# A change to a kernel

A Trainium2 kernel in Tile. Each change is traced through the code before it is run; then its result is given, and at the end why.

## The inputs

From the reference program:

~~~python
D_MODEL = 1024
BATCH = 1
SEQ = 4096
DEPTH = 1
CHUNK = 64
Q_BLOCK = 128
D_MIX = D_MODEL
W_ATTN = D_MIX // 2
W_RWKV = D_MIX - W_ATTN
ATTN_HEAD_DIM = 64
ATTN_HEADS = W_ATTN // (2 * ATTN_HEAD_DIM)
RWKV_HEAD_DIM = 64
RWKV_HEADS = W_RWKV // RWKV_HEAD_DIM
DECAY_LORA = max(32, int(round(1.8 * D_MODEL ** 0.5 / 32)) * 32)
AAA_LORA = max(32, int(round(1.8 * D_MODEL ** 0.5 / 32)) * 32)
RMS_EPS = 1e-6
SUBLN_EPS = 1e-5
GN_EPS = 1e-5 * RWKV_HEAD_DIM
SPLITS = (W_ATTN, W_ATTN, W_ATTN, W_ATTN,
          W_RWKV, W_RWKV, W_RWKV, DECAY_LORA, AAA_LORA, W_RWKV)
D_IN = sum(SPLITS)
SHIFT_WIDTH = 3 * W_RWKV + DECAY_LORA + AAA_LORA
kernel_name = "hymba_diffattn_rwkv7_chunk_causal"
_first_inputs = setup_inputs
_narrow_inputs = setup_inputs
~~~

The reference program's inputs, by name, type and shape:

~~~text
x: float32 [1, 4096, 1024]
norm_g: float32 [1, 1024]
w_in: float32 [1, 1024, 4224]
lambda_q1: float32 [1, 64]
lambda_k1: float32 [1, 64]
lambda_q2: float32 [1, 64]
lambda_k2: float32 [1, 64]
subln_g: float32 [1, 128]
shift_mu: float32 [1, 1664]
w0: float32 [1, 512]
w2: float32 [1, 64, 512]
a0: float32 [1, 512]
a2: float32 [1, 64, 512]
k_k: float32 [1, 512]
k_a: float32 [1, 512]
r_k: float32 [1, 8, 64]
ln_x_g: float32 [1, 512]
ln_x_b: float32 [1, 512]
w_out: float32 [1, 1024, 1024]
final_g: float32 [1024]
~~~

## The kernel

This version passes the check below. Parts that the changes do not touch are left out, as marked.

~~~python
import math
from contextlib import ExitStack
import concourse.bass as bass
import concourse.tile as tile
from concourse import mybir
from concourse.masks import make_identity
from concourse._compat import with_exitstack
F32 = mybir.dt.float32
F32R = mybir.dt.float32r
I32 = mybir.dt.int32
AF = mybir.ActivationFunctionType
ALU = mybir.AluOpType
AX = mybir.AxisListType
PSUM = bass.MemoryType.PSUM
DRAM = bass.MemoryType.DRAM
C_Q, C_K, C_V, C_GA, C_R, C_KB, C_VB, C_WA, C_GB = 0, 512, 1024, 1536, 2048, 2560, 3072, 3584, 3712
LAM_INIT = 0.8 - 0.6 * math.exp(-0.3 * 0)
NEG_HALF_E = -0.5 * math.exp(-0.5)
RMS_EPS = 1e-6
SUBLN_EPS = 1e-5
# ... lines 21 to 32 stand in the diff
def rr(ap):
    return ap.bitcast(F32R)
@with_exitstack
def hymba_kernel(
    ctx: ExitStack,
    tc: tile.TileContext,
    x, norm_g, w_in, lambda_q1, lambda_k1, lambda_q2, lambda_k2, subln_g, shift_mu,
    w0, w2, a0, a2, k_k, k_a, r_k, ln_x_g, ln_x_b, w_out, final_g,
    out,
    phases=(1, 2, 3),
    scratch=None,
):
    nc = tc.nc
    S, D = x.shape[1], x.shape[2]
    KD = D // 128
    NB = S // BT
    NU = S // 256
    x, out = x[0], out[0]
    w_in, w_out = w_in[0], w_out[0]
    cst = ctx.enter_context(tc.tile_pool(name="cst", bufs=1))
    dram = ctx.enter_context(tc.tile_pool(name="dram", bufs=1, space=DRAM))
    def scr(name, shape, dt=F32):
        if scratch is not None and name in scratch:
# ... lines 56 to 59 left out
    v_d = scr("v_d", [S, 512])
    ga_d = scr("ga_d", [S, 512])
    rb_d = scr("rb_d", [4, 128, S])
    kb_d = scr("kb_d", [4, 128, S])
    wa_d = scr("wa_d", [128, S])
    vb_d = scr("vb_d", [S + 1, 512])
    gb_d = scr("gb_d", [S, 512])
    mix_d = scr("mix_d", [S, D])
    ws_d = scr("ws_d", [17, 4, 128, 1024])
# ... lines 69 to 74 left out
    def rsqrt(dst, src, scale, eps):
        n = src.shape[-1]
        nc.gpsimd.tensor_scalar(dst, src, scale, eps, ALU.mult, ALU.add)
        nc.gpsimd.tensor_tensor(dst, dst, mhalf[: src.shape[0], :n], ALU.pow)
# ... lines 79 to 88 left out
def _phase1(ctx, tc, nc, e):
    x, w_in, norm_g, shift_mu = e["x"], e["w_in"], e["norm_g"], e["shift_mu"]
    S, D, KD, NB, NU = e["S"], e["D"], e["KD"], e["NB"], e["NU"]
    ident, rsqrt = e["ident"], e["rsqrt"]
    q_d, k_d, v_d, ga_d = e["q_d"], e["k_d"], e["v_d"], e["ga_d"]
    rb_d, kb_d, wa_d, vb_d, gb_d, mix_d = e["rb_d"], e["kb_d"], e["wa_d"], e["vb_d"], e["gb_d"], e["mix_d"]
    ws_d = e["ws_d"]
    NT = BT // 256
    rp = ctx.enter_context(tc.tile_pool(name="rp", bufs=1))
    rt2 = ctx.enter_context(tc.tile_pool(name="rt2", bufs=W["tb1"]))
    sml = ctx.enter_context(tc.tile_pool(name="sml", bufs=2))
    c1 = ctx.enter_context(tc.tile_pool(name="c1", bufs=1))
    xp = ctx.enter_context(tc.tile_pool(name="xp", bufs=1))
    xtp = ctx.enter_context(tc.tile_pool(name="xtp", bufs=1))
    wsp = ctx.enter_context(tc.tile_pool(name="wsp", bufs=W["wb"]))
    pop = ctx.enter_context(tc.tile_pool(name="pop", bufs=1))
    stg = ctx.enter_context(tc.tile_pool(name="stg", bufs=W["sb"]))
    ps_g = ctx.enter_context(tc.tile_pool(name="ps_g", bufs=3, space=PSUM))
    ps_c = ctx.enter_context(tc.tile_pool(name="ps_c", bufs=1, space=PSUM))
    ps_y = ctx.enter_context(tc.tile_pool(name="ps_y", bufs=1, space=PSUM))
    ps_j = ctx.enter_context(tc.tile_pool(name="ps_j", bufs=W["pj"], space=PSUM))
    def pair_cols(dst, src):
        for hf in range(2):
            nc.sync.dma_start(dst[64 * hf:64 * hf + 64], src[0, 256 * hf:256 * hf + 256].rearrange("(p f) -> f p", p=4))
    def stack_rows(dst, src):
        for hf in range(2):
            lo = 256 * (1 - hf)
            nc.sync.dma_start(dst[64 * hf:64 * hf + 64], src[:, lo:lo + 256].to_broadcast([64, 256]))
    bg = {}
    xh = xtp.tile([128, KD, BT], F32R, name="xh")
    xl = xtp.tile([128, KD, BT], F32R, name="xl")
    assert NT == 2
    xraw = {}
    def x_load(b, t):
# ... lines 123 to 129 stand in the diff
    def x_norm(b, t, junk=None):
        for xv in xraw[b, t]:
            ss = sml.tile([128, 2], F32, tag="ss", name="ss")
            for hf in range(2):
                jk = ps_g.tile([128, 512], F32, tag="pg", name="jk") if junk is None else junk
                nc.scalar.activation(jk, xv[:, 512 * hf:512 * hf + 512], AF.Square, accum_out=ss[:, hf:hf + 1])
            rs = sml.tile([128, 1], F32, tag="rs", name="rs")
            nc.vector.tensor_tensor(rs, ss[:, 0:1], ss[:, 1:2], ALU.add)
            rsqrt(rs, rs, 1.0 / D, RMS_EPS)
            nc.vector.tensor_scalar_mul(xv, xv, rs)
    def x_trans(b, t):
        xs = xraw.pop((b, t))
        ts = slice(256 * t, 256 * t + 256)
        for k2 in range(KD // 2):
            pt = ps_g.tile([128, 2, 256], F32, tag="pg", name="pt")
            for kk in range(2):
                k = 2 * k2 + kk
                for s in range(2):
                    nc.tensor.transpose(pt[:, kk, 128 * s:128 * s + 128], xs[s][:, 128 * k:128 * k + 128], ident)
            for kk in range(2):
                k = 2 * k2 + kk
# ... lines 151 to 240 stand in the diff
            nc.scalar.activation(o, po, AF.Copy, scale=om_f[:, gi:gi + 1])
            mu = mu_f[:, gi:gi + 1]
            nc.vector.scalar_tensor_tensor(o[:, 1:512], in0=po[:, 0:511], scalar=mu, in1=o[:, 1:512], op0=ALU.mult, op1=ALU.add)
            nc.vector.scalar_tensor_tensor(o[:, 0:1], in0=carry[:, gi:gi + 1], scalar=mu, in1=o[:, 0:1], op0=ALU.mult, op1=ALU.add)
            nc.vector.tensor_copy(carry[:, gi:gi + 1], po[:, 511:512])
            nc.sync.dma_start(dst[:, t0:t0 + 512], o)
        return f
    def ev_split(dst, h, t0):
        def f(po):
            a = stg.tile([128, 512], F32R, tag="st", name="sh")
            b = stg.tile([128, 512], F32R, tag="st", name="sl")
            nc.scalar.copy(a, po)
            nc.vector.tensor_tensor(b, po, fr(a), ALU.subtract)
# ... lines 254 to 321 stand in the diff
    HELD = min(NB, W["held"])
    for b in range(NB - HELD):
        order += [("r", b), ("a", b)]
# ... lines 325 to 340 stand in the diff
    UN = {}
    cdone, odone, bvd = [0], [0], [0]
    pre = {}
    def tmp(nm):
        return rt2.tile([128, 2, 256], F32, tag="tmp", name=nm)
    def load_rk(u, hp):
        t0 = 256 * u
        p2 = slice(2 * hp, 2 * hp + 2)
        rr_, kr = tmp("rr"), tmp("kr")
        nc.sync.dma_start(rr_, rb_d[p2, :, t0:t0 + 256].rearrange("j p t -> p j t"))
        nc.sync.dma_start(kr, kb_d[p2, :, t0:t0 + 256].rearrange("j p t -> p j t"))
        return rr_, kr
    def p_load(u):
        wa = sml.tile([128, 256], F32, tag="wa", name="wa", bufs=1)
        nc.sync.dma_start(wa, wa_d[:, 256 * u:256 * u + 256])
        pre[u] = (wa, load_rk(u, 0))
    p1done, gsdone = [0], [0]
    PU = {}
    def p1_unit(u):
        while odone[0] < 2 * (u - 2) or cdone[0] < 4 * (u - 1) or gsdone[0] < u:
            yield 1
        ARF = rp.tile([128, 4, 4, 2, 64], F32, tag="ARF", name="ARF", bufs=2)
        WC = sml.tile([128, 4, 4], F32, tag="WC", name="WC", bufs=3)
        BON = sml.tile([128, 4, 4], F32, tag="BON", name="BON", bufs=3)
        RN = sml.tile([128, 4, 4], F32, tag="RN", name="RN", bufs=3)
        rnv = RN.rearrange("p (a b) j -> p a b j", b=2)
        wa, nx = pre.pop(u)
# ... lines 368 to 371 left out
        for i in range(2):
            hi, lo = slice(64 * i, 64 * i + 64), slice(64 - 64 * i, 128 - 64 * i)
            nc.scalar.copy(wah[i][hi], wa[hi])
            nc.vector.tensor_tensor(wah[i][lo], wa[hi], fr(wah[i][hi]), ALU.subtract)
        yield W["a0"]
        for hp in range(2):
            p2 = slice(2 * hp, 2 * hp + 2)
            rv, kr = nx
            pw = ps_g.tile([128, 2, 256], F32, tag="pg", name="pw")
            pa = ps_g.tile([128, 2, 256], F32, tag="pg", name="pa")
            for j in range(2):
                for i, po in enumerate((pw, pa)):
                    nc.tensor.matmul(po[:, j], lrh[i][:, 2 * hp + j], wah[i], start=True, stop=False)
                    nc.tensor.matmul(po[:, j], lrl[i][:, 2 * hp + j], wah[i], start=False, stop=True)
            q2 = tmp("q2")
# ... lines 387 to 389 left out
            lw = tmp("lw")
            tha = tmp("tha")
            for j in range(2):
                nc.scalar.activation(lw[:, j], pw[:, j], AF.Tanh, scale=0.5, bias=w0h[:, 2 * hp + j:2 * hp + j + 1])
            pss = ps_g.tile([128, 2, 2, 2], F32, tag="pg", name="pss")
# ... lines 395 to 411 left out
            f = tmp("f")
# ... lines 413 to 415 left out
            ec = sml.tile([128, 8, 65], F32, tag="ec", name="ec", bufs=1)
# ... lines 417 to 428 left out
            nc.vector.tensor_tensor(arv[:, :, 1], v3(rv), ec[:, :, 1:65], ALU.mult)
            rk = rv
            nc.gpsimd.tensor_tensor(rk, rv, km, ALU.mult)
# ... lines 432 to 435 left out
            for hf in range(2):
                sl = slice(64 * hf, 64 * hf + 64)
                nc.vector.tensor_tensor(bkv[sl, :, 1 - hf], v3(km)[sl], v3(en)[sl], ALU.mult)
# ... lines 439 to 441 left out
            for hf in range(2):
                sl = slice(64 * hf, 64 * hf + 64)
                nc.vector.scalar_tensor_tensor(bkv[sl, :, hf], in0=v3(tha)[sl], scalar=-0.5, in1=v3(en)[sl], op0=ALU.mult, op1=ALU.mult)
            yield W["a8"]
            pbn = ps_g.tile([128, 2, 2, 2], F32, tag="pg", name="pbn")
# ... lines 447 to 451 left out
            yield W["ba"]
            bov = BON.rearrange("p (a b) j -> p a b j", b=2)
            for par in range(2):
                for hf in range(2):
                    nc.scalar.copy(bov[64 * hf:64 * hf + 64, :, par, p2], pbn[64 * par:64 * par + 64, :, :, 1 - hf])
            yield W["a9"]
        PU[u] = (ARF, WC, BON, RN, BKF)
    def p2_unit(u):
        while u not in PU:
            yield 1
        ARF, WC, BON, RN, BKF = PU.pop(u)
# ... lines 463 to 465 left out
        for c in range(4):
            while cdone[0] < 4 * u + c + 1 - W["gb"]:
                yield 1
            GS[c] = rp.tile([128, 4, 2, 128], F32, tag="GS", name="GS", bufs=W["gb"])
            bkt[c] = rp.tile([128, 4, 128], F32, tag="bkt", name="bkt", bufs=W["gb"])
            pgs = [ps_g.tile([128, 4, 128], F32, tag="pg", name="pgg") for _ in range(2)]
            for j in range(4):
                for h in range(2):
                    sl = slice(64 * h, 64 * h + 64)
                    nc.tensor.matmul(
                        pgs[h][:, j], BKF[sl, j, c].rearrange("p s t -> p (s t)"),
                        ARF[sl, j, c].rearrange("p s t -> p (s t)"), start=True, stop=True)
# ... lines 478 to 481 left out
            pbk = ps_g.tile([128, 4, 128], F32, tag="pg", name="pbk")
# ... lines 483 to 485 left out
            nc.scalar.copy(bkt[c], pbk)
            for q in range(4):
                sl = slice(32 * q, 32 * q + 32)
                nc.scalar.copy(DG[sl, 4 * c:4 * c + 4], GS[c][sl, :, q // 2, 32 * (q % 2):32 * (q % 2) + 32])
# ... lines 490 to 495 left out
        nc.gpsimd.iota(TL, pattern=[[1, 32], [-2, 16]], base=0, channel_multiplier=0, allow_small_or_imprecise_dtypes=True)
# ... lines 497 to 512 left out
        pz = ps_g.tile([128, 16, 32], F32, tag="pg", name="pz")
# ... lines 514 to 521 left out
        while cdone[0] < 4 * (u - 1):
            yield
        Zs = rp.tile([128, 16, 32], F32, tag="e2", name="Zs", bufs=3)
        nc.scalar.copy(Zs[32:64], pz[32:64])
        nc.vector.tensor_copy(Zs[96:128], pz[96:128])
        for q in range(4):
            sl = slice(32 * q, 32 * q + 32)
            nc.scalar.copy(TT[sl, :, 32 * (q % 2):32 * (q % 2) + 32], DT[sl])
        for c in range(4):
            for h in range(2):
                sl = slice(64 * h, 64 * h + 64)
                nc.gpsimd.tensor_scalar(GS[c][sl, :, h, 0:64], ARF[sl, :, c, 0], 1.0, 0.0, ALU.mult, ALU.add)
        yield W["b6"]
        pt = ps_g.tile([128, 16, 32], F32, tag="pg", name="ptt")
# ... lines 536 to 542 left out
        nc.scalar.copy(TT[0:32, :, 32:64], pt[0:32])
# ... lines 544 to 547 left out
    def load_v(g):
        t0 = 128 * g
        vs = rp.tile([128, 2, 256], F32, tag="vs", name="vs", bufs=2)
        vp = rp.tile([128, 2, 256], F32, tag="vp", name="vp", bufs=1)
        for hf in range(2):
            cl = slice(256 * (1 - hf), 256 * (1 - hf) + 256)
            sl = slice(64 * hf, 64 * hf + 64)
            nc.sync.dma_start(vs[sl], vb_d[t0 + 1:t0 + 129, cl].rearrange("(c p) d -> p c d", p=64))
            nc.sync.dma_start(vp[sl], vb_d[t0:t0 + 128, cl].rearrange("(c p) d -> p c d", p=64))
        return vs, vp
    def shift_v(vs, vp):
        nc.gpsimd.tensor_tensor(vp, vp, vs, ALU.subtract)
# ... lines 560 to 562 left out
        return rp.tile([128, 4, 4, 64], F32, tag="svu", name="svu", bufs=2)
    def fill_v(svu, vs, c):
        src = vs[:, c].rearrange("p (o n) -> p o n", o=1)
        lo = svu[0:64].rearrange("p (a b) j d -> p a b (j d)", b=2)[:, :, 1]
        hi = svu[64:128].rearrange("p (a b) j d -> p a b (j d)", b=2)[:, :, 0]
        nc.scalar.copy(lo, src[0:64].broadcast_to([64, 2, 256]))
        nc.vector.tensor_copy(hi, src[64:128].broadcast_to([64, 2, 256]))
    posts = []
    def c_stream():
        svu = new_svu()
# ... lines 573 to 575 left out
        py = None
        for ch in range(4 * NU):
            u, c = divmod(ch, 4)
            while u not in UN:
# ... lines 580 to 582 left out
                pl = ps_y.tile([128, 2, 4, 64], F32, tag="py", name="pl").rearrange("p a b c -> p (a b c)")
                nc.tensor.matmul(pl[:, 0:1], orow, lam, start=True, stop=True)
                nc.vector.tensor_copy(e["nlam"], pl[:, 0:1])
            if c % 2 == 0:
                while odone[0] < ch // 2 - 1:
                    yield
                if vnext is not None:
                    vs = vnext
                else:
                    vs, vp = load_v(ch // 2)
                    yield W["c0"]
# ... lines 594 to 600 left out
            if c % 2 == 1 and vnext is not None:
# ... lines 602 to 612 left out
            for j in range(4):
                for h in range(2):
                    sl = slice(64 * h, 64 * h + 64)
                    nc.tensor.matmul(pu[sl, j], TT[sl, 4 * c + j], xs[sl, j], start=True, stop=True)
            if c % 2 == 0:
                py = ps_y.tile([128, 2, 4, 64], F32, tag="py", name="py")
            for j in range(4):
                for h in range(2):
                    sl = slice(64 * h, 64 * h + 64)
                    ot = slice(64 * (1 - h), 64 * (1 - h) + 64)
                    nc.tensor.matmul(py[ot, c % 2, j], ARF[sl, j, c, 1], svu[sl, h, j],
                                     start=(c % 2 == 0 and j == 0), stop=False, skip_group_check=True)
# ... lines 625 to 627 left out
            if vnext is None and ch + 2 < 4 * NU and c % 2 == 0 and bvd[0] >= ch // 2 and done_r[0] * BT >= 64 * (ch + 4):
                vnext, vp = load_v(ch // 2 + 1)
            yield W["c5"]
            for h in range(2):
                sl = slice(64 * h, 64 * h + 64)
                nc.vector.tensor_tensor(svu[sl, 2 + h], pu[sl], RN[sl, c].rearrange("p (j o) -> p j o", o=1).to_broadcast([64, 4, 64]), ALU.mult)
# ... lines 634 to 637 left out
            for j in range(4):
                for h in range(2):
                    sl = slice(64 * h, 64 * h + 64)
                    ot = slice(64 * (1 - h), 64 * (1 - h) + 64)
                    nc.tensor.matmul(py[ot, c % 2, j], GS[c][:, j, h, 64:128], svu[:, 2 + h, j],
                                     start=False, stop=(c % 2 == 1 and j == 3), skip_group_check=True)
                if j == 1:
                    yield W["c7"]
            for h in range(2):
                sl = slice(64 * h, 64 * h + 64)
                nc.vector.tensor_tensor(nsv[sl, h], pst[sl], svu[sl, h], ALU.add)
            for h in range(2):
                sl = slice(64 * h, 64 * h + 64)
                nc.vector.tensor_tensor(nsv[sl, h], nsv[sl, h], WC[sl, :, c:c + 1].to_broadcast([64, 4, 64]), ALU.mult)
            if c % 2 == 1 and vnext is not None:
# ... lines 653 to 655 left out
            if c % 2 == 1:
                posts.append((ch // 2, py, vs, BON))
            cdone[0] += 1
            if c == 3:
                UN.pop(u)
    def g8(a):
        return a.rearrange("p c (j d) -> p (c j) d", d=64)
    def o_stream():
        for g in range(2 * NU):
            while not posts:
                yield
            _, py, vs, BON = posts.pop(0)
            t0, c2 = 128 * g, g % 2
            yv = pop.tile([128, 2, 256], F32, tag="yv", name="yv")
            nc.scalar.copy(yv, py.rearrange("p c j d -> p c (j d)"))
            bon = BON[:, 2 * c2:2 * c2 + 2].rearrange("p c (j o) -> p (c j) o", o=1)
            bv = pop.tile([128, 2, 256], F32, tag="bv", name="bv")
# ... lines 673 to 680 left out
            sq = pop.tile([128, 2, 256], F32, tag="sq", name="sq")
# ... lines 682 to 686 left out
            gb = pop.tile([128, 2, 256], F32, tag="sq", name="gb")
            for hf in range(2):
                cl = slice(256 * (1 - hf), 256 * (1 - hf) + 256)
                nc.sync.dma_start(gb[64 * hf:64 * hf + 64], gb_d[t0:t0 + 128, cl].rearrange("(c p) d -> p c d", p=64))
            yield W["o3"]
            yield W["o4"]
            nc.vector.tensor_tensor(g8(yv), g8(yv), vr.unsqueeze(2).broadcast_to([128, 8, 64]), ALU.mult)
            nc.vector.tensor_tensor(yv, yv, lng.unsqueeze(1).broadcast_to([128, 2, 256]), ALU.mult)
            yield W["o5"]
            nc.vector.tensor_tensor(yv, yv, bv, ALU.add)
            nc.vector.scalar_tensor_tensor(yv.rearrange("p c d -> p (c d)"), in0=yv.rearrange("p c d -> p (c d)"), scalar=0.5, in1=gb.rearrange("p c d -> p (c d)"), op0=ALU.mult, op1=ALU.mult)
            for hf in range(2):
                sl = slice(64 * hf, 64 * hf + 64)
                cl = 512 + 256 * (1 - hf)
                nc.sync.dma_start(mix_d[t0:t0 + 128, cl:cl + 256].rearrange("(c p) d -> p c d", p=64), yv[sl])
            odone[0] += 1
            yield W["o6"]
    def p1_stream():
        for u in range(NU):
            while done_r[0] * BT < 256 * (u + 1):
                yield 1
            p_load(u)
            yield W["ld"]
            yield from p1_unit(u)
    def p2_stream():
        for u in range(NU):
            yield from p2_unit(u)
    for n, (kind, b) in enumerate(order):
# ... lines 715 to 738 stand in the diff
    pair_cols(mu_f[:, 1:5], shift_mu[:, 0:512])
    pair_cols(mu_f[:, 5:9], shift_mu[:, 512:1024])
    om_f = c1.tile([128, 9], F32, name="om_f")
    nc.vector.tensor_scalar(om_f, mu_f, -1.0, 1.0, ALU.mult, ALU.add)
    carry = c1.tile([128, 9], F32, name="carry")
    nc.vector.memset(carry, 0.0)
    for _ in range(W["ms"]):
        next(mg)
    mu_v = c1.tile([128, 256], F32, name="mu_v")
    stack_rows(mu_v, shift_mu[:, 1024:1536])
    lng = c1.tile([128, 256], F32, name="lng")
    stack_rows(lng, e["ln_x_g"])
    lnb = c1.tile([128, 256], F32, name="lnb")
    stack_rows(lnb, e["ln_x_b"])
    w0h = c1.tile([128, 4], F32, name="w0h")
    pair_cols(w0h, e["w0"])
    nc.vector.tensor_scalar_mul(w0h, w0h, 0.5)
    a0h = c1.tile([128, 4], F32, name="a0h")
    pair_cols(a0h, e["a0"])
    nc.vector.tensor_scalar_mul(a0h, a0h, 0.5)
    kkg = c1.tile([128, 4], F32, name="kkg")
    pair_cols(kkg, e["k_k"])
# ... lines 761 to 767 left out
    w2a2 = tmp("w2a2").rearrange("p a (b d) -> p a b d", d=64).rearrange("p a (q h) d -> p (a q) h d", h=2)
# ... lines 769 to 774 left out
    for i in range(2):
        hi = slice(64 * i, 64 * i + 64)
        for k in range(2):
            nc.scalar.copy(lrh[i][64 * k:64 * k + 64], wlv[hi])
        for k in range(2):
            nc.vector.tensor_tensor(lrl[i][64 * k:64 * k + 64], wlv[hi], fr(lrh[i][hi]), ALU.subtract)
# ... lines 781 to 793 left out
    for hf in range(2):
        sl = gmask[64 * hf:64 * hf + 64]
        nc.gpsimd.affine_select(out=sl[:, 0], in_=sl[:, 0], pattern=[[1, 64]], compare_op=ALU.is_gt, fill=0.0, base=0, channel_multiplier=-1)
        nc.gpsimd.affine_select(out=sl[:, 1], in_=sl[:, 1], pattern=[[1, 64]], compare_op=ALU.is_ge, fill=0.0, base=0, channel_multiplier=-1)
# ... lines 798 to 801 left out
    nc.gpsimd.iota(lane, pattern=[[0, 1]], base=0, channel_multiplier=1)
# ... lines 803 to 808 left out
    nc.sync.dma_start(vb_d[0:1, :], TTs[0].rearrange("p a b -> p (a b)")[0:1, 0:512])
    lt = pop.tile([128, 512], F32, tag="yv", name="lt")
    lv = lt[0:1, 0:256].rearrange("o (i d) -> o i d", i=4)
    for i, n in enumerate(("lambda_q1", "lambda_k1", "lambda_q2", "lambda_k2")):
# ... lines 813 to 820 left out
    orow = pop.tile([128, 512], F32, tag="bv", name="orow")[0:1, 0:128]
    nc.vector.memset(orow, 1.0)
    nc.vector.tensor_tensor(lam, ls[:, 1:2], ls[:, 0:1], ALU.subtract)
    nc.vector.tensor_scalar_add(lam, lam, -LAM_INIT)
    with ExitStack():
        side = [p1_stream(), p2_stream(), c_stream(), o_stream()]
        wait = {g: 0 for g in side}
        dfl = dict(zip(side, W["df"]))
        def tick():
            for g in list(side):
# ... lines 831 to 833 left out
                try:
                    wait[g] = (next(g) or dfl[g]) - 1
                except StopIteration:
                    side.remove(g)
        for _ in mg:
            tick()
        while side:
# ... lines 841 to 844 left out
def _phase2(ctx, tc, nc, e):
    S = e["S"]
    ident, mhalf, zcol, nlam = e["ident"], e["mhalf"], e["zcol"], e["nlam"]
    q_d, k_d, v_d, ga_d, mix_d = e["q_d"], e["k_d"], e["v_d"], e["ga_d"], e["mix_d"]
    NR = S // 128
    NKB = S // 1024
    c2 = ctx.enter_context(tc.tile_pool(name="c2", bufs=1))
    qp = ctx.enter_context(tc.tile_pool(name="qp", bufs=4))
    sml = ctx.enter_context(tc.tile_pool(name="sml2", bufs=8))
# ... lines 854 to 858 left out
    kk = ctx.enter_context(tc.tile_pool(name="kk", bufs=4))
# ... lines 860 to 862 left out
    ps_o = ctx.enter_context(tc.tile_pool(name="ps_o", bufs=1, space=PSUM))
# ... lines 864 to 875 left out
    assert sorted(flat) == [(h, i) for h in range(4) for i in range(NR)]
# ... lines 877 to 879 left out
    def op(eng, cost, fn, deps=(), prio=5, lat=None):
        o = Op()
        o.eng, o.cost, o.fn, o.prio = eng, cost, fn, prio
        o.deps = [d for d in dict.fromkeys(deps) if d is not None]
        o.lat = {"PE": 290, "SP": 2200}.get(eng, 130) if lat is None else lat
# ... lines 885 to 887 left out
        for d in o.deps:
            d.outs.append(o)
        o.start = o.end = None
        ops.append(o)
        return o
    RING = 96
    XW = W["xw"]
    RT = RING // 2 * 128
# ... lines 896 to 900 left out
    def load_k(h, b):
        k = (kk if b else kk0).tile([128, 2, 1024], F32, tag="k", name="k")
# ... lines 903 to 905 left out
    def load_v(h, b):
        v = (vv if b else vv0).tile([128, 8, 128], F32, tag="v", name="v")
        nc.sync.dma_start(v, v_d[1024 * b:1024 * b + 1024, 128 * h:128 * h + 128].rearrange("(n p) d -> p n d", p=128))
        vt[h, b] = v
    def load_q(h, i2):
        ta = qp.tile([128, 2, 256], F32, tag="ta", name="ta")
        tb = qp.tile([128, 2, 256], F32, tag="tb", name="tb")
        for i in range(2):
            src = q_d[h, i].rearrange("m d t -> d m t")[:, :, 256 * i2:256 * i2 + 256]
            nc.sync.dma_start(ta[64 * i:64 * i + 64], src)
            nc.sync.dma_start(tb[64 - 64 * i:128 - 64 * i], src)
        qt[h, i2] = (ta, tb)
    class Feed:
        def __init__(self, keys_of, load, cap, cost, lead):
            self.uses, self.ops, self.prev = {}, {}, {}
            order, hist = [], {}
            for n, r in enumerate(flat):
                for k in keys_of(r):
                    if k not in self.prev:
                        c, bufs = cap(k)
                        hs = hist.setdefault(c, [])
                        self.prev[k] = hs[-bufs] if len(hs) >= bufs else None
                        hs.append(k)
                        order.append(k)
            self.load, self.cost = load, cost
        def get(self, k):
            if k not in self.ops:
                p = self.prev[k]
                self.ops[k] = op("SP", self.cost, lambda: self.load(*k), self.uses.get(p, ()))
            return self.ops[k]
        def use(self, k, o):
            self.uses.setdefault(k, []).append(o)
# ... lines 938 to 941 left out
    def spans(off, n, w):
        res, c = [], 0
        while c < n:
            x = min(n - c, w - c % w, RT - (off + c) % RT)
            res.append((c, (off + c) % (RING * 128), x))
            c += x
        return res
    owner = [None] * RING
    fins = []
    qks, ts, pvs, evs, ttrs = [], [], [], [], []
    prog = {}
    state = {}
    pos = 0
    nrow = {}
    for t, sr in enumerate(srows):
        tot = sum(i + 1 for _, i in sr)
# ... lines 958 to 962 left out
    for ri, (h, i) in enumerate(flat):
        nk = 128 * (i + 1)
        off = pos
        pos = (pos + nk) % (RING * 128)
        st = {}
        t, acc, tot = nrow[h, i]
        nw = (nk + 1023) // 1024 + 1
        gate = fins[ri - 7] if ri >= 7 else None
        ql = QF.get((h, i // 2))
        rt = []
        def a_row(st=st):
# ... lines 974 to 979 left out
            st["ss"] = sml.tile([128, 1], F32, tag="ss2", name="ss")
        qs = slice(128 * (i % 2), 128 * (i % 2) + 128)
        nmx = 0
        for b in range(i // 8 + 1):
            n = min(1024, nk - 1024 * b)
            kl = KF.get((h, b))
            slots = [((off // 128) + 8 * b + j) % RING for j in range(n // 128)]
            wdeps = [owner[x] for x in slots]
            cuts = [(c, ro, x) for c, ro, x in spans(off, nk, 1024) if 1024 * b <= c < 1024 * b + n]
            for m in range(2):
                def qk(h=h, i=i, b=b, m=m, n=n, st=st, qs=qs, first=(b == 0 and m == 0), a_row=a_row):
                    if first:
# ... lines 992 to 1000 left out
                q = op("PE", sum(2 * min(512, n - c) / 2.4 + 6 for c in range(0, n, 512)), qk,
                       [ql, kl, gate, ttrs[-2] if len(ttrs) >= 2 else None], lat=W["pelat"])
                prog[q] = t + (acc + 8 * b + m * n / 256) / tot
                qks.append(q)
                KF.use((h, b), q)
                QF.use((h, i // 2), q)
                for ci, (c, ro, x) in enumerate(cuts):
# ... lines 1008 to 1014 left out
                    rt.append(tt)
                ttrs.append(tt)
            nmx += len(cuts)
        def f_nm(st=st, n=nmx):
            nc.vector.tensor_reduce(st["nm"], st["mx"][:, :, :n], AX.X, ALU.max, negate=True)
        nm = op("DVE", 75, f_nm, rt, prio=0)
        ex, le = [], 0
        for c, ro, x in spans(off, nk, XW if ri < len(flat) - W["xn"] else W["xl"]):
            for m in range(2):
                def f_ex(m=m, ro=ro, x=x, st=st, j=le):
                    nc.scalar.activation(rg(m, ro, x), rg(m, ro, x), AF.Exp, bias=st["nm"][:, m:m + 1],
                                         accum_out=st["lp"][:, m, j:j + 1])
                ex.append(op("ACT", 0.833 * x + 280, f_ex, [nm], prio=5))
            le += 1
        def f_ls(st=st, n=le):
            nc.vector.tensor_reduce(st["ls"], st["lp"][:, :, :n], AX.X, ALU.add)
        def f_rl(st=st):
            nc.vector.reciprocal(st["rl"], st["ls"])
        def f_rho(st=st):
# ... lines 1034 to 1039 left out
        for c, ro, x in spans(off, nk, W["cw"]):
# ... lines 1041 to 1044 left out
            cb.append((c, x, op("DVE", x / 0.96 + 130, f_cb, [rho], prio=2)))
        ng = (i + 4) // 4
        pv = None
        for g in range(ng):
            n = min(4, i + 1 - 4 * g)
            def f_t(g=g, n=n, off=off, st=st):
                tp = ps_t.tile([128, 4, 128], F32, tag="tp", name="tp")
                for j in range(n):
                    c = (off + 512 * g + 128 * j) % (RING * 128)
                    nc.tensor.transpose(tp[:, j], rg(0, c, 128), ident)
                st["tp", g] = tp
            tq = op("PE", 110 * n, f_t,
                    [y for c, x, y in cb if c < 512 * g + 128 * n and c + x > 512 * g] + [evs[-W["tb"]] if len(evs) >= W["tb"] else None],
                    lat=W["pelat"])
            prog[tq] = t + W["lag2"] + (acc + 4 * g) / tot
            ts.append(tq)
            for j in range(n):
                owner[((off // 128) + 4 * g + j) % RING] = tq
            def f_ev(g=g, n=n, st=st):
                pt = pp.tile([128, 4, 128], F32, tag="pt", name="pt", bufs=W["pb"])
                nc.scalar.copy(pt[:, :n], st.pop(("tp", g))[:, :n])
                st["pt", g] = pt
            ev = op("ACT", 107 * n + 52, f_ev, [tq, pvs[-W["pb"]] if len(pvs) >= W["pb"] else None], prio=1)
            evs.append(ev)
            def f_pv(g=g, n=n, h=h, i=i, st=st):
                if g == 0:
                    st["po"] = ps_o.tile([128, 128], F32, tag="po", name="po")
                pt = st.pop(("pt", g))
                for j in range(n):
                    kb = 4 * g + j
                    nc.tensor.matmul(st["po"], pt[:, j], vt[h, kb // 8][:, kb % 8], start=(kb == 0), stop=(kb == i))
            vl = VF.get((h, g // 2))
            dp = [ev, vl, pv]
            if g == 0:
                dp.append(state.get("o1"))
            pv = op("PE", 218 * n, f_pv, dp, lat=W["pelat"])
            prog[pv] = t + W["lag2"] + (acc + 4 * g) / tot - 0.01
            pvs.append(pv)
            VF.use((h, g // 2), pv)
        def f_ga(h=h, i=i, st=st):
            st["ga"] = pp.tile([128, 128], F32, tag="ga", name="ga")
            nc.sync.dma_start(st["ga"], ga_d[128 * i:128 * i + 128, 128 * h:128 * h + 128])
        def f_g1(st=st):
            nc.gpsimd.tensor_tensor(st["ga"], st["ga"], sgc, ALU.mult)
        def f_o1(st=st):
            st["o1"] = pp.tile([128, 128], F32, tag="o1", name="o1")
            nc.scalar.activation(st["o1"], st["po"], AF.Copy, scale=st["rl"][:, 0:1])
        def f_sq(st=st):
            st["oq"] = pp.tile([128, 128], F32, tag="oq", name="oq")
            nc.scalar.activation(st["oq"], st["o1"], AF.Square, accum_out=st["ss"])
        def f_s1(st=st):
            nc.gpsimd.tensor_scalar(st["ss"], st["ss"], 1.0 / 128, SUBLN_EPS, ALU.mult, ALU.add)
        def f_s2(st=st):
            nc.gpsimd.tensor_tensor(st["ss"], st["ss"], mhalf[:, :1], ALU.pow)
        def f_g2(st=st):
            nc.gpsimd.tensor_scalar(st["ga"], st["ga"], st["ss"], 0.0, ALU.mult, ALU.add)
        def f_oq(st=st):
            nc.gpsimd.tensor_tensor(st["oq"], st["o1"], st["ga"], ALU.mult)
        late = ri >= len(flat) - W["le"]
# ... lines 1104 to 1114 left out
        fins.append(op("ACT", 60, f_st, [o], prio=0, lat=2200) if late else op("SP", 700, f_st, [o], prio=0))
# ... lines 1116 to 1119 left out
    def release(o):
        rdy[o] = max([d.end + (d.lat if d.eng != o.eng else SELF[d.eng]) for d in o.deps], default=0.0)
        ready[o.eng].append(o)
    n0 = 0
    for o in ops:
        if o.eng == "SP" and not o.deps and n0 < W["l0"]:
            n0 += 1
            o.cost = o.lat = 0
        if o.left == 0:
            release(o)
    order = []
    while len(order) < len(ops):
        be, bt = None, None
        for k, l in ready.items():
            if l:
                x = max(free[k], min(rdy[o] for o in l))
                if bt is None or x < bt:
                    be, bt = k, x
        c = [o for o in ready[be] if rdy[o] <= bt + 1e-9]
        if be == "PE":
            o = min(c, key=lambda o: (prog[o], o.seq))
        else:
            o = min(c, key=lambda o: (o.prio, o.seq))
# ... lines 1143 to 1145 left out
        order.append(o)
        for z in o.outs:
            z.left -= 1
            if z.left == 0:
                release(z)
# ... lines 1151 to 1156 left out
def _phase3(ctx, tc, nc, e):
    S, D, KD = e["S"], e["D"], e["KD"]
    ident, rsqrt, x, out, w_out, mix_d = e["ident"], e["rsqrt"], e["x"], e["out"], e["w_out"], e["mix_d"]
    NR = S // 128
    c3a = ctx.enter_context(tc.tile_pool(name="c3a", bufs=1, reuse_waits="tile"))
    jp = ctx.enter_context(tc.tile_pool(name="jp3", bufs=3, reuse_waits="tile"))
    sml = ctx.enter_context(tc.tile_pool(name="sml3", bufs=24, reuse_waits="tile"))
    c3b = ctx.enter_context(tc.tile_pool(name="c3b", bufs=1, reuse_waits="tile"))
    c3c = ctx.enter_context(tc.tile_pool(name="c3c", bufs=1, reuse_waits="tile"))
    c3d = ctx.enter_context(tc.tile_pool(name="c3d", bufs=1, reuse_waits="tile"))
# ... lines 1167 to 1169 left out
    xp = ctx.enter_context(tc.tile_pool(name="xp3", bufs=6, reuse_waits="tile"))
    c3e = ctx.enter_context(tc.tile_pool(name="c3e", bufs=1, reuse_waits="tile"))
    ps_t = ctx.enter_context(tc.tile_pool(name="ps_t3", bufs=3, space=PSUM, reuse_waits="tile"))
    ps_o = ctx.enter_context(tc.tile_pool(name="ps_o3", bufs=4, space=PSUM, reuse_waits="tile"))
# ... lines 1174 to 1192 left out
    def proj(r):
        mh, ml = mt.pop(r)
        xv = xi.pop(r)
        for f in range(2):
            po = ps_o.tile([128, 512], F32, tag="po", name="po")
# ... lines 1198 to 1203 left out
            if r == NR - 1:
                if f == 0:
                    jk = jp.tile([128, D], F32, tag="jk", name="jk")
                    s2 = sml.tile([128, 2], F32, tag="ss3", name="s2")
                nc.scalar.activation(jk[:, fs], xv[:, fs], AF.Square, accum_out=s2[:, f:f + 1])
        if r < NR - 1:
            jk = jp.tile([128, D], F32, tag="jk", name="jk")
            ss = sml.tile([128, 2], F32, tag="ss3", name="ss")[:, 0:1]
            nc.scalar.activation(jk, xv, AF.Square, accum_out=ss)
        else:
            ss = s2[:, 0:1]
# ... lines 1215 to 1224 left out
    raw = []
    wl = [c3e.tile([128, D], F32R, name=f"wol{KD - 1 - k}") for k in range(KD)][::-1]
    for k in range(KD):
        raw.append((c3a if k < 5 else c3b).tile([128, D], F32, name=f"wr{k}"))
# ... lines 1229 to 1231 left out
    for k in range(KD):
        wh.append((c3b if k < 1 else c3c if k < 3 else c3d).tile([128, D], F32R, name=f"woh{k}"))
# ... lines 1234 to 1254 left out
def kernel(**inputs):
# ... lines 1256 to 1262 left out
    for name in _INS:
        a = _np.ascontiguousarray(inputs[name])
        arrays[f"in_{name}_dram"] = a
        args.append(nc.dram_tensor(f"in_{name}_dram", a.shape, _mybir.dt.from_np(a.dtype), kind="ExternalInput").ap())
    for i, (shape, dtype) in enumerate(_OUTS):
        dt = _mybir.dt.from_np(_np.dtype(dtype))
        args.append(nc.dram_tensor(f"out_{i}_dram", shape, dt, kind="ExternalOutput").ap())
# ... lines 1270 to 1274 left out
~~~

## The check

Each version is built for the chip and then run in the instruction-level simulator with its race detector on. The run must end, and the outputs must be finite and agree with the reference within bounds. A version can fail by a data race, a semaphore race, a deadlock, NaN or inf, wrong values, a read of memory that it has not written, or a refusal by the build. The simulator fills memory that was never written with NaN and refuses most reads of bytes that still belong to an earlier tile. Tile gives a tile its slot at its first write; tiles of one tag take their slots in the order in which the code first writes them, while other ready work may be reordered; a deadlock over slots is found when the kernel is built.

## Change 1, to the kernel above

~~~diff
--- before.py
+++ after.py
@@ -21,12 +21,12 @@
 GN_EPS = 1e-5 * 64
 BT = 512
 W = dict(
-    xn=2, xl=1024, sw=1024, np=2, le=3, l0=8, gb=5, pj=3, sb=4, wb=6, tb1=7, wm=0,
+    xn=2, xl=1024, sw=1024, np=2, le=3, l0=8, gb=5, pj=3, sb=4, wb=8, tb1=7, wm=0,
     xw=2048, cw=512, pl=1, pelat=330, tb=3, pb=3, lag2=2.0, ms=40, a0=2, a1=2, a2=2, a3=2,
     a4=2, a5=2, a6=2, a7=2, a8=2, a9=2, b0=2, b1=2, b2=2, b3=2, b4=2, b5=2,
     b6=2, b7=2, b8=1, b9=1, c0=10, c1=8, c2=2, c3=2, c4=1, c5=1, c6=2, c7=3,
     c8=2, o0=2, o1=4, o2=2, o3=4, o4=2, o5=2, o6=1, held=5, el=1, pz=18, ld=14,
-    ba=2, df=[2, 2, 2, 2],
+    ba=2, spr=1, df=[2, 2, 2, 2],
 )
 def fr(ap):
     return ap.bitcast(F32)
@@ -123,7 +123,7 @@
         xs = []
         for s in range(2):
             r0 = b * BT + t * 256 + s * 128
-            xv = xp.tile([128, D], F32, tag=f"xv{t}{s}", name="xv")
+            xv = xp.tile([128, D], F32, tag=f"xv{s}", name="xv")
             nc.sync.dma_start(xv, x[r0:r0 + 128, :])
             xs.append(xv)
         xraw[b, t] = xs
@@ -151,90 +151,88 @@
                 nc.scalar.activation(xh[:, k, ts], pt[:, kk], AF.Copy, scale=g_t[:, k:k + 1])
                 nc.vector.scalar_tensor_tensor(xl[:, k, ts], in0=pt[:, kk], scalar=g_t[:, k:k + 1], in1=fr(xh[:, k, ts]), op0=ALU.mult, op1=ALU.subtract)
             yield
-    wq = []
-    wt, wr, wkey = {}, {}, {}
-    def w_tile(i, q):
-        w = wsp.tile([128, 2, 2, 256], F32R, tag="w", name="w")
-        wt[i, q] = (w[:, 0], w[:, 1])
-        return w
-    def w_kept(i, q):
-        n = wq[i][1]
-        return ws_d[wkey[wq[i][0][0][0]], q][:, :4 * n].rearrange("p (a k c) -> p a k c", a=2, k=2)
-    def w_raw(i, q):
-        if i >= len(wq) or not wq[i][2]:
+    RING = W["wb"]
+    jobs, tiles, first_tile = [], [], []
+    wt, wr, wkey, seen = {}, {}, {}, {}
+    nprep, nraw, nuse = [0], [0], [0]
+    def w_kept(n):
+        key, q, _, _, _, w = tiles[n]
+        return ws_d[key, q % 4][:, :4 * w]
+    def raw_next():
+        while nraw[0] < len(tiles) and not tiles[nraw[0]][3]:
+            nraw[0] += 1
+        if nraw[0] >= len(tiles):
             return
-        cols, n, _ = wq[i]
+        n = nraw[0]
+        nraw[0] += 1
+        _, q, cols, _, _, w = tiles[n]
         raw = stg.tile([128, 2, 256], F32, tag="st", name="raw")
+        if w == 256 and cols[0][1] == 512:
+            nc.sync.dma_start(raw.rearrange("p k c -> p (k c)"), w_in[128 * q:128 * q + 128, cols[0][0]:cols[0][0] + 512])
+            wr[n] = raw
+            return
         src = w_in[256 * q:256 * q + 256, :].rearrange("(k p) c -> p k c", p=128)
         if len(cols) == 1:
-            c, w = cols[0]
-            nc.sync.dma_start(raw[:, :, 0:w], src[:, :, c:c + w])
+            c, cw = cols[0]
+            nc.sync.dma_start(raw[:, :, 0:cw], src[:, :, c:c + cw])
         else:
             rv = raw.rearrange("p k (i u c) -> p k i u c", i=2, u=2)
             for kk in range(2):
-                for uu, (c, w) in enumerate(cols):
-                    nc.sync.dma_start(rv[:, kk, :, uu], src[:, kk, c:c + w].rearrange("p (i c) -> p i c", i=2))
-        wr[i, q] = raw
-    def w_split(i, q):
-        if i >= len(wq) or not wq[i][2]:
+                for uu, (c, cw) in enumerate(cols):
+                    nc.sync.dma_start(rv[:, kk, :, uu], src[:, kk, c:c + cw].rearrange("p (i c) -> p i c", i=2))
+        wr[n] = raw
+    def prep():
+        n = nprep[0]
+        if n >= len(tiles):
             return
-        n = wq[i][1]
-        raw = wr.pop((i, q))
-        w = w_tile(i, q)
-        nc.scalar.copy(w[:, 0, :, :n], raw[:, :, :n])
-        nc.vector.tensor_tensor(w[:, 1, :, :n], raw[:, :, :n], fr(w[:, 0, :, :n]), ALU.subtract)
-        nc.sync.dma_start(w_kept(i, q), fr(w[:, :, :, :n]))
-    def w_load(i, q):
-        if i >= len(wq) or wq[i][2]:
+        nprep[0] += 1
+        key, q, cols, fresh, store, w = tiles[n]
+        t = wsp.tile([128, 2, 2, 256], F32R, tag="w", name="w")
+        wt[n] = t
+        kept = w_kept(n).rearrange("p (a k c) -> p a k c", a=2, k=2)
+        if not fresh:
+            nc.sync.dma_start(fr(t[:, :, :, :w]), kept)
             return
-        n = wq[i][1]
-        w = w_tile(i, q)
-        nc.sync.dma_start(fr(w[:, :, :, :n]), w_kept(i, q))
-    def w_start(i):
-        w_load(i, 0)
-        w_load(i, 1)
-        for q in range(3):
-            w_raw(i, q)
-    def w_hook(i, first, last, k):
-        if last and k == 1:
-            w_load(i + 1, 2)
-        if last and k == 3:
-            w_load(i + 1, 3)
-        if first and k == 2:
-            w_split(i + 1, 0)
-            w_raw(i + 1, 3)
-        if first and k == 5:
-            w_split(i + 1, 1)
-        if last and k == 5:
-            w_split(i + 1, 2)
-        if last and k == 6:
-            w_split(i + 1, 3)
-    def mm3(po, ah, al, bh, bl, k, start=None):
-        nc.tensor.matmul(po, ah, bh, start=(k == 0) if start is None else start, stop=False, skip_group_check=start is not None)
-        nc.tensor.matmul(po, ah, bl, start=False, stop=False, skip_group_check=start is not None)
-        nc.tensor.matmul(po, al, bh, start=False, stop=(k == KD - 1), skip_group_check=start is not None)
-    def fm_groups(i, parts, evacs):
+        raw = wr.pop(n)
+        nc.scalar.copy(t[:, 0, :, :w], raw[:, :, :w])
+        nc.vector.tensor_tensor(t[:, 1, :, :w], raw[:, :, :w], fr(t[:, 0, :, :w]), ALU.subtract)
+        if store:
+            nc.sync.dma_start(kept, fr(t[:, :, :, :w]))
+        raw_next()
+    def release(n):
+        assert n == nuse[0], (n, nuse[0])
+        nuse[0] += 1
+        wt.pop(n)
+        prep()
+    def mm3(po, ah, al, bh, bl, k):
+        nc.tensor.matmul(po, ah, bh, start=(k == 0), stop=False)
+        nc.tensor.matmul(po, ah, bl, start=False, stop=False)
+        nc.tensor.matmul(po, al, bh, start=False, stop=(k == KD - 1))
+    def fm_groups(n0, parts, evacs):
         for p, c0 in enumerate(parts):
             po = ps_j.tile([128, BT], F32, tag="pj", name="pjf")
             sl = slice(c0, c0 + 128)
             for k in range(KD):
-                h, l = wt[i, k // 2]
-                mm3(po, h[:, k % 2, sl], l[:, k % 2, sl], xh[:, k], xl[:, k], k)
-                w_hook(i, p == 0, p == len(parts) - 1, k)
+                w = wt[n0 + k // 2]
+                mm3(po, w[:, 0, k % 2, sl], w[:, 1, k % 2, sl], xh[:, k], xl[:, k], k)
+                if p == len(parts) - 1 and k % 2 == 1:
+                    release(n0 + k // 2)
                 yield
             evacs[p](po)
-    def tm_group(i, t, evac, side_x=None):
-        po = ps_j.tile([128, 2, 256], F32, tag="pj", name="pjt")
+    def tm_part(n0, ss, evac, last, side_x=None):
+        pos = [ps_j.tile([128, BT], F32, tag="pj", name="pjt") for _ in ss]
         for k in range(KD):
-            h, l = wt[i, k // 2]
-            for s in range(2):
-                sl = slice(256 * t + 128 * s, 256 * t + 128 * s + 128)
-                mm3(po[:, s], xh[:, k, sl], xl[:, k, sl], h[:, k % 2], l[:, k % 2], k, start=(k == 0 and s == 0))
-            w_hook(i, t == 0, t == NT - 1, k)
-            if side_x is not None and k % 2 == 1:
-                next(side_x, None)
-            yield
-        evac(po)
+            w = wt[n0 + k]
+            for s, po in zip(ss, pos):
+                sl = slice(128 * s, 128 * s + 128)
+                mm3(po, xh[:, k, sl], xl[:, k, sl], w[:, 0].rearrange("p a c -> p (a c)"), w[:, 1].rearrange("p a c -> p (a c)"), k)
+                if last and s == ss[-1]:
+                    release(n0 + k)
+                if side_x is not None:
+                    next(side_x, None)
+                yield
+        for s, po in zip(ss, pos):
+            evac(s)(po)
     def ev_shift(gi, dst, t0):
         def f(po):
             o = stg.tile([128, 512], F32, tag="st", name="st")
@@ -254,68 +252,73 @@
             for i, o in enumerate((a, b)):
                 nc.sync.dma_start(dst[h, i].rearrange("m d t -> (m d) t")[:, t0:t0 + 512], fr(o))
         return f
-    def ev_tok(dst, c0, t0, gate):
+    def ev_tok(dst, t0, gate):
         def f(po):
-            o = stg.tile([128, 2, 256], F32, tag="st", name="st")
+            o = stg.tile([128, 512], F32, tag="st", name="st")
             if gate:
                 nc.scalar.activation(o, po, AF.Tanh, scale=0.5)
                 nc.vector.scalar_tensor_tensor(o, in0=o, scalar=1.0, in1=po, op0=ALU.add, op1=ALU.mult)
             else:
                 nc.scalar.copy(o, po)
-            nc.sync.dma_start(dst[t0:t0 + 256, c0:c0 + 256].rearrange("(a p) c -> p a c", p=128), o)
+            nc.sync.dma_start(dst[t0:t0 + 128, :], o)
         return f
+    def paced(g, steps):
+        for n in range(64):
+            if n in steps:
+                next(g, None)
+            yield
+    def x_half1(b):
+        yield
+        x_norm(b, 1)
+        yield
+        yield from x_trans(b, 1)
+    def x_half0(b):
+        yield from x_trans(b, 0)
+        x_load(b, 1)
+        yield
     def tile_job(i, kind, parts, evs, nxt):
-        w_start(i + 1)
+        n0 = first_tile[i]
         if kind == "f":
             assert not bg
-            yield from fm_groups(i, parts, [ev(0) for ev in evs])
-        else:
-            if nxt is not None:
-                for t in range(NT):
-                    x_norm(nxt, t)
-            sx = None
-            for t in range(NT):
-                if t in bg:
-                    yield from bg.pop(t)
-                yield from tm_group(i, t, evs[0](t), sx)
-                if nxt is not None:
-                    if t == 0:
-                        sx = x_trans(nxt, 0)
-                    elif t == 1:
-                        yield from sx
-                        bg[1] = x_trans(nxt, 1)
-        for q in range(4):
-            wt.pop((i, q))
+            yield from fm_groups(n0, parts, [ev(0) for ev in evs])
+            return
+        if nxt is not None:
+            x_norm(nxt, 0)
+        half1 = bg.pop(1, None)
+        side = paced(x_half1(half1), (1, 3, 5, 7, 9, 11, 13)) if half1 is not None else None
+        for s in range(2):
+            yield from tm_part(n0, (s,), evs[0], False, side)
+        if side is not None:
+            for _ in side:
+                pass
+        side = paced(x_half0(nxt), (1, 3, 5, 7, 8)) if nxt is not None else None
+        yield from tm_part(n0, (2, 3), evs[0], True, side)
+        if nxt is not None:
+            for _ in side:
+                pass
+            bg[1] = nxt
     def tiles_r(b):
         T0 = b * BT
-        r = [([(C_WA, 128)], 128, "f", [0], [lambda t2: ev_shift(0, wa_d, T0 + 512 * t2)])]
+        tok = lambda base, dst, gate: ([(base, 512)], 256, "t", None, [lambda s: ev_tok(dst, T0 + 128 * s, gate)])
+        r = [tok(C_VB, vb_d[1:], False)]
         for base, dst, g0 in ((C_R, rb_d, 1), (C_KB, kb_d, 5)):
             for j in range(2):
                 evs = [
                     (lambda t2, i=i, j=j, g0=g0, dst=dst: ev_shift(g0 + 2 * j + i, dst[2 * j + i], T0 + 512 * t2)) for i in range(2)
                 ]
                 r.append(([(base + 128 * j, 128), (base + 256 + 128 * j, 128)], 256, "f", [0, 128], evs))
-        if b:
-            r.append(r.pop(0))
-        for base, dst, gate in ((C_VB, vb_d[1:], False), (C_GB, gb_d, True)):
-            for j in range(2):
-                r.append(([(base + 256 * j, 256)], 256, "t", None,
-                          [lambda t, j=j, dst=dst, gate=gate: ev_tok(dst, 256 * j, T0 + 256 * t, gate)]))
-        if b:
-            r.insert(0, r.pop(5))
+        r.append(([(C_WA, 128)], 128, "f", [0], [lambda t2: ev_shift(0, wa_d, T0 + 512 * t2)]))
+        r.append(tok(C_GB, gb_d, True))
         return r
     def tiles_a(b):
         T0 = b * BT
-        r = []
+        tok = lambda base, dst, gate: ([(base, 512)], 256, "t", None, [lambda s: ev_tok(dst, T0 + 128 * s, gate)])
+        r = [tok(C_V, v_d, False)]
         for base, dst in ((C_Q, q_d), (C_K, k_d)):
             for j in range(2):
                 evs = [(lambda t2, i=i, j=j, dst=dst: ev_split(dst, 2 * j + i, T0 + 512 * t2)) for i in range(2)]
                 r.append(([(base + 256 * j, 256)], 256, "f", [0, 128], evs))
-        for base, dst, gate in ((C_V, v_d, False), (C_GA, ga_d, True)):
-            for j in range(2):
-                r.append(([(base + 256 * j, 256)], 256, "t", None,
-                          [lambda t, j=j, dst=dst, gate=gate: ev_tok(dst, 256 * j, T0 + 256 * t, gate)]))
-        r.insert(0, r.pop(4))
+        r.append(tok(C_GA, ga_d, True))
         return r
     done_r = [0]
     order = []
@@ -325,16 +328,15 @@
     order += [("r", b) for b in range(NB - HELD, NB)] + [("a", b) for b in reversed(range(NB - HELD, NB))]
     tl = []
     def main():
-        for t in range(NT):
-            yield from x_trans(0, t)
-        for q in range(4):
-            w_split(0, q)
-            if q == 0:
-                w_raw(0, 3)
-        for i, (k, parts, evs, nxt, pre, rdone) in enumerate(tl):
+        x_norm(0, 0)
+        yield from x_trans(0, 0)
+        x_load(0, 1)
+        bg[1] = 0
+        for _ in range(RING):
+            prep()
+        for i, (k, parts, evs, nxt, pre, rdone) in enumerate(jobs):
             if pre is not None:
-                for t in range(NT):
-                    x_load(pre, t)
+                x_load(pre, 0)
             yield from tile_job(i, k, parts, evs, nxt)
             if rdone:
                 done_r[0] += 1
@@ -715,24 +717,26 @@
         ts = tiles_r(b) if kind == "r" else tiles_a(b)
         nb = order[n + 1][1] if n + 1 < len(order) else b
         for m, (cols, w, k, parts, evs) in enumerate(ts):
-            kept = cols[0][0] in wkey
-            wkey.setdefault(cols[0][0], len(wkey))
-            wq.append((cols, w, not kept))
+            c = cols[0][0]
+            seen[c] = seen.get(c, 0) + 1
+            first_tile.append(len(tiles))
+            for q in range(4 if k == "f" else 8):
+                key = (c, q // 4)
+                wkey.setdefault(key, len(wkey))
+                keep = 1 + wkey[c, 0] % 2 if W["spr"] else 1
+                tiles.append((wkey[key], q, cols, seen[c] <= keep, seen[c] == keep, w))
             nxt = nb if (m == len(ts) - 1 and nb != b) else None
             pre_b = nb if (m == len(ts) - 2 and nb != b) else None
-            tl.append((k, parts, evs, nxt, pre_b, kind == "r" and m == len(ts) - 1))
+            jobs.append((k, parts, evs, nxt, pre_b, kind == "r" and m == len(ts) - 1))
     x_load(0, 0)
     g_t = c1.tile([128, KD], F32, name="g_t")
     nc.sync.dma_start(g_t, norm_g[0].rearrange("(k p) -> p k", p=128))
     for q in range(3):
-        w_raw(0, q)
-    x_load(0, 1)
+        raw_next()
     if W["wm"]:
         pwm = ps_j.tile([128, 2, 256], F32, tag="pj", name="pwm").rearrange("p a b -> p (a b)")
         for _ in range(W["wm"]):
             nc.tensor.matmul(pwm[:, 0:128], ident, ident, start=True, stop=True)
-    x_norm(0, 0)
-    x_norm(0, 1, rt2.tile([128, 512], F32, tag="tmp", name="jk"))
     mg = main()
     mu_f = c1.tile([128, 9], F32, name="mu_f")
     nc.sync.dma_start(mu_f[:, 0:1], shift_mu[0, 1536:1664].rearrange("(p o) -> p o", o=1))
~~~

### Trace

1. Hunks in diff order.
 - `W`: `wb` 6 to 8, new `spr=1`; `sb=4` and `pj=3` unchanged.
 - `x_load`: tags `xv{t}{s}` become `xv{s}`, four tags to two.
 - Weight code: `w_raw`/`w_split`/`w_load`/`w_hook` become one ring over `tiles`, with `raw_next`, `prep`, `release`. Token groups become 128 x 512 with 8 tiles per job, each holding 128 rows by 512 columns.
 - `ev_tok`: one [128, 512] stage, a row-block store.
 - `paced`, `x_half1`, `x_half0`, `tile_job`: x work spread over the matmuls.
 - `tiles_r`, `tiles_a`: new job order.
 - `main` and setup: first x half only, `prep()` eight times, three `raw_next()`, keys `(c, q // 4)` for `ws_d`.

2. Space. A `w` tile is 2*2*256*4 = 4096 B per partition; two more add 8192 B. Two `xv` tags of 1024*4 B leave, which removes 8192 B. The sum is unchanged. PSUM holds 3+1+1+3 = 8 banks, and `pjt` is 512 fp32, one bank.

3. x order. Is a half overwritten too early? `x_load(0, 1)` writes `xv0`, `xv1` after `x_trans(0, 0)`, so its slots come free when the transposes end. `bg[1] = 0` passes `half1 is not None`. Job 0: `paced` gives seven steps at 1,3,...,13 within the 16 yields of s=0 and s=1: one bare, one norm, four transposing, one ending. The half at columns 256..511 is written before s=2 reads it. At the last job of a block, s=2,3 read columns 256..511 while `x_half0` writes 0..255, whose readers s=0,1 come earlier. `x_load(pre, 0)` comes at the job before, after half 1 was transposed in the block's first job. This closes.

4. Ring. At a job start `nprep = nuse + 8`. A token job needs exactly 8 tiles, an "f" job 4. `release` asserts `n == nuse[0]`; in `fm_groups` it runs only at the last part and odd k, giving n0..n0+3; in `tm_part` once per k with `last`. In order, and every `wt` lookup finds its tile.

5. `ws_d` keys. VB 0,1; R0 2; R1 3; KB0 4; KB1 5; WA 6; GB 7,8; V 9,10; Q0 11; Q1 12; K0 13; K1 14; GA 15,16. That is 17, matching `[17, 4, 128, 1024]`. `keep = 1 + wkey[c, 0] % 2`: one fresh pass for VB, R0, KB0, WA, Q1, K1; two for R1, KB1, GB, V, Q0, K0, GA. The store comes at `seen[c] == keep`, and later passes load it. No unwritten read. In the token form `raw` holds 512 flat values, and `w` viewed as (a c) restores the same column order.

6. Tag `st` with 4 slots: who holds them? `raw_next` skips tiles that are not fresh with `while ... not tiles[nraw[0]][3]: nraw[0] += 1`, and each fresh `prep` ends in `raw_next()`. Three raws are started at setup, so three stay live until fresh tiles run out, however far ahead the next fresh tile lies. `ev_shift` and `ev_tok` take one stage each: 3 + 1 = 4. `ev_split` takes `a` and `b`, and `tensor_tensor(b, po, fr(a), ...)` needs both: 3 + 2 = 5. Does this stop the build, or can a raw be freed by later work?

7. First trip, block 0, Q0 part 0. Ring: Q0's and Q1's four tiles; raws K0 q0,q1,q2. `b` finds no slot. Part 1's matmuls use another `pj` bank and need nothing from `b`. Their first release lets `prep` of K0 q0 read its raw, and that slot goes to `b`, which precedes the next raw in tag order. So the count of 5 alone is not fatal.

8. Middle trip, K0 part 1. Ring: K1's four and GA q0..q3; raws GA q4,q5,q6. `b` waits for the prep of GA q4, which follows the first release in K1 part 1. Banks: K0 p1 held, K1 p0, K1 p1 make three. That progresses, barely.

9. K1 part 1 of block 0. Its releases prep GA q4..q7. After GA q4 the raw is GA q7. After GA q5 the next fresh tile is sought: the following block order entry is ("r", 1), since `order` starts r0, a0, r1. VB has seen=2 > keep=1, eight tiles skipped; R0 (key 2) likewise, four skipped; R1 (key 3) has keep=2 and is fresh. So the raws are R1 q0,q1,q2 once GA q7 is prepared, all first written in the code before `evacs[1](po)`. Then `a` takes the fourth slot and `b` has none.

10. What frees one? The raw of R1 q0 is released only by its `prep`. In `w` tag order VB's eight and R0's four tiles come before it. VB q0 takes the slot of GA q0, freed after the matmuls of `tm_part(n0, (2, 3), ...)`. Those need a `pj` bank. Banks: K1 p1's `po` is still to be read by the subtraction that writes `b`; GA s=0 and s=1 fill the other two, and their `ev_tok` stages stand behind `b` in tag `st`, so neither is evacuated. s=2 finds no third free bank.

11. Cycle: `b` -> slot of raw R1 q0 -> its prep -> `w` slots of GA -> GA s=2 matmuls -> `pj` bank -> evacuation of K1 p1 -> `b`. Can reordering escape? Stages of tag `st` are first written in code order and the raws precede `b`; `a` is read by that same subtraction. No other reader frees a slot. The left-out lines in the side streams cannot read these raws. The old code had 2 raws live at such a point (after `w_split(i+1, 0)` and `w_split(i+1, 1)`), 2 + 2 = 4, and none after the last part.

12. Remaining places: `mm3` with `start=(k == 0)` writes a whole own bank per token group, so no group clears another's bits. DRAM stores `dst[t0:t0 + 128, :]` cover T0 + 128 s, s=0..3, all 512 rows. Both close.

13. Weighing: values, space and x ordering hold. The fault is slot exhaustion of `st` at K1 part 1 of the first attention block, independent of timing. The forecast is a deadlock found while the kernel is built.

Verdict before the run: it deadlocks (chance of passing: 7 in 100).

### Result

The version deadlocked.

~~~text
DeadlockException: Deadlock detected!
Tile w_2164 (needed by I-2165, InstDMACopy from kernel.py::194) is waiting for a slot of tag 'w' (without tag= or offset=, a tile's tag is its name) of pool 'wsp' (bufs=8); all of that tag's slots are held by w_1741, w_1757, w_1779, w_1799, w_1910, w_1930, w_1950, w_1972.
Tile sl_1992 (needed by I-1994, InstTensorTensor from kernel.py::251) is waiting for a slot of tag 'st' of pool 'stg' (bufs=4); all of that tag's slots are held by raw_1933, raw_1953, raw_1975, sh_1991.
Tile pjt_2156 (needed by I-2158, InstMatmult from kernel.py::208) is waiting for a slot of tag 'pj' of pool 'ps_j' (bufs=3); all of that tag's slots are held by pjf_1901, pjt_2017, pjt_2096.
Tile ec_4211 (needed by I-4212, InstMemset from kernel.py::419) is waiting for a slot of tag 'ec' (without tag= or offset=, a tile's tag is its name) of pool 'sml' (bufs=1); all of that tag's slots are held by ec_3935.
Tile xv_4590 (needed by I-4591, InstDMACopy from kernel.py::127) is waiting for a slot of tag 'xv0' of pool 'xp' (bufs=1); all of that tag's slots are held by xv_2242.
Tile xv_4592 (needed by I-4593, InstDMACopy from kernel.py::127) is waiting for a slot of tag 'xv1' of pool 'xp' (bufs=1); all of that tag's slots are held by xv_2244.
Tile pgg_2451 (needed by I-2453, InstMatmult from kernel.py::477) is waiting for a slot of tag 'pg' of pool 'ps_g' (bufs=3); all of that tag's slots are held by pt_2370, pt_2402, pt_2439.
Tile svu_3846 (needed by I-3925, InstTensorCopy from kernel.py::570) is waiting for a slot of tag 'svu' (without tag= or offset=, a tile's tag is its name) of pool 'rp' (bufs=2); all of that tag's slots are held by svu_3109, svu_3706.
Tile bv_4285 (needed by I-4286, InstTensorTensor from kernel.py::675) is waiting for a slot of tag 'bv' (without tag= or offset=, a tile's tag is its name) of pool 'pop' (bufs=1); all of that tag's slots are held by bv_3943.
[cut]
~~~

## Trying a fix

Steps 9 to 11 found this fault. `sl_1992` is `b`; `raw_1933`, `raw_1953`, `raw_1975` and `sh_1991` fill `st`, `pjt_2156` is GA's s=2, and `w_2164` waits on GA's eight. The skipping `while` in `raw_next` sets it off; a repair must bound its reach over stored tiles.

~~~diff
--- before.py
+++ after.py
@@ -160,11 +160,11 @@
         return ws_d[key, q % 4][:, :4 * w]
     def raw_next():
-        while nraw[0] < len(tiles) and not tiles[nraw[0]][3]:
-            nraw[0] += 1
         if nraw[0] >= len(tiles):
             return
         n = nraw[0]
         nraw[0] += 1
-        _, q, cols, _, _, w = tiles[n]
+        _, q, cols, fresh, _, w = tiles[n]
+        if not fresh:
+            return
         raw = stg.tile([128, 2, 256], F32, tag="st", name="raw")
         if w == 256 and cols[0][1] == 512:
@@ -193,4 +193,5 @@
         if not fresh:
             nc.sync.dma_start(fr(t[:, :, :, :w]), kept)
+            raw_next()
             return
         raw = wr.pop(n)
~~~

Every `prep` now moves `nraw` by one tile, so `nraw` stays at `nprep` + 3 and each fresh tile finds its raw. After K1 the window holds stored VB or V tiles, hence no raw, and `a` and `b` fit. Elsewhere three raws with `ev_split` need only the next "f" job's first release, within three banks. No space is added. The remaining risk is a fault that the deadlock hid, perhaps in the side streams or the x halves. Chance of passing: 84 in 100.

The patched version passed the check.

The run confirms that the bounded window lets the build finish with right values; the patched version was not run on a chip. The patch cures the fault and gives up raw fetches more than three tiles ahead. The same slip stands a second time in the failing version, after part 1 of Q0 in block 1: K1 is stored there, the skip reaches GA q0, q1 and q2, and their preps need K0's matmuls, for which no bank is left. The patch removes that place too. Bounding the reach is not the only possible repair, as the try says: a fifth slot of `st` would hold three raws with `a` and `b`, if the space allows it. Two forecast claims are loose: at `if nraw[0] >= len(tiles):` `nraw` stops, so `nprep` + 3 fails at the end, and a part 0 evacuation needs its own job's part 1 release.

## Why change 1 failed

Tiles of one tag take their slots in the order of their first writes, as the check's text states. Where the slots of a tag do not hold both the tiles fetched ahead and the evacuation that comes after them, one of the fetched tiles must therefore be consumable without that evacuation. Before the change `w_start(i + 1)` and `w_hook` fetched raws for the next job alone and split all of them before the last part's evacuation.

The trace in hindsight. The forecast of a deadlock was right. Steps 9 to 11 decided it and hold. The failed build settles the doubt of step 6 and the question of escape by reordering in step 11. The remark there that side streams cannot read these raws touched left-out lines; no printed name of theirs contradicts it. The forecasts of steps 3, 5 and 12 on values could not be tried in the failing version, since no program was built. The patched version keeps those lines and passed, which agrees with them.

To carry over. When prefetched tiles share a tag with evacuation tiles and the prefetch may skip entries, count the live prefetches plus the largest evacuation, then follow what must happen before the oldest prefetch is consumed, including PSUM banks held by that evacuation.
